# Weight-buffer handling for the seven-product feed-forward stage: combined weight forms built in place in the `wq` tiles

A Trainium2 kernel in Tile, reviewed for correctness before it was run.

## The reference

~~~python
import jax, jax.numpy as jnp
from jax import lax
import numpy as np
D_MODEL = 2048
BATCH = 1
SEQ = 512
DEPTH = 1
CHUNK = 64
Q_BLOCK = 128
D_MIX = D_MODEL
HGRN_WIDTH = D_MIX // 2
HGRN_DK = 128
HGRN_HEADS = HGRN_WIDTH // HGRN_DK
HGRN_DV = HGRN_WIDTH // HGRN_HEADS
FOX_WIDTH = D_MIX - HGRN_WIDTH
FOX_HEAD_DIM = 128
FOX_HEADS = FOX_WIDTH // FOX_HEAD_DIM
D_FF = ((8 * D_MODEL // 3 + 255) // 256) * 256
CONV_WIDTH = 3
EPS = 1e-6
FOX_GATE_BIAS_OFFSET = 2.0
IN_SIZES = (HGRN_HEADS * HGRN_DK, HGRN_HEADS * HGRN_DK, HGRN_WIDTH, HGRN_WIDTH,
            FOX_WIDTH, FOX_WIDTH, FOX_WIDTH, FOX_HEADS)
D_IN = sum(IN_SIZES)
kernel_name = "hymba_hgrn2_fox_convffn_block"
def rmsnorm(x, gain):
    x32 = x.astype(jnp.float32)
    y = x32 * lax.rsqrt(jnp.mean(x32 * x32, axis=-1, keepdims=True) + EPS) * gain.astype(jnp.float32)
    return y.astype(x.dtype)
def gla_chunkwise(q, k, v, logf):
    B, H, L, DK = q.shape
    DV = v.shape[-1]
    N = L // CHUNK
    r = lambda t: t.reshape(B, H, N, CHUNK, t.shape[-1])
    q, k, v, logf = r(q), r(k), r(v), r(logf)
    b = jnp.cumsum(logf, axis=-2)
    b_last = b[..., -1:, :]
    q_dec = q * jnp.exp(b)
    k_dec = k * jnp.exp(-b)
    k_end = k * jnp.exp(b_last - b)
    mask = jnp.tril(jnp.ones((CHUNK, CHUNK), dtype=bool))
    attn = jnp.einsum('bhnck,bhnsk->bhncs', q_dec, k_dec)
    attn = jnp.where(mask, attn, 0.0)
    o_intra = jnp.einsum('bhncs,bhnsv->bhncv', attn, v)
    chunk_decay = jnp.exp(b_last[..., 0, :])
    def step(S, xs):
        qd, ke, vv, dc = xs
        o = jnp.einsum('bhck,bhkv->bhcv', qd, S)
        S = dc[..., None] * S + jnp.einsum('bhck,bhcv->bhkv', ke, vv)
        return S, o
    xs = (jnp.moveaxis(q_dec, 2, 0), jnp.moveaxis(k_end, 2, 0),
          jnp.moveaxis(v, 2, 0), jnp.moveaxis(chunk_decay, 2, 0))
    S0 = jnp.zeros((B, H, DK, DV), jnp.float32)
    _, o_inter = lax.scan(step, S0, xs)
    o = o_intra + jnp.moveaxis(o_inter, 0, 2)
    return o.reshape(B, H, L, DV)
def hgrn2_mixer(q, f_logit, inp, g, lb, norm_gain):
    B, L, _ = q.shape
    dt = q.dtype
    heads = lambda t, d: t.reshape(B, L, HGRN_HEADS, d).transpose(0, 2, 1, 3).astype(jnp.float32)
    qh = heads(q, HGRN_DK) * (HGRN_DK ** -0.5)
    zh = heads(f_logit, HGRN_DK)
    vh = heads(inp, HGRN_DV)
    lbh = lb.astype(jnp.float32).reshape(HGRN_HEADS, HGRN_DK)[None, :, None, :]
    f = lbh + (1.0 - lbh) * jax.nn.sigmoid(zh)
    kh = 1.0 - f
    o = gla_chunkwise(qh, kh, vh, jnp.log(f))
    o = o * lax.rsqrt(jnp.mean(o * o, axis=-1, keepdims=True) + EPS) * norm_gain.astype(jnp.float32)
    o = o * jax.nn.silu(heads(g, HGRN_DV))
    return o.transpose(0, 2, 1, 3).reshape(B, L, HGRN_WIDTH).astype(dt)
def fox_mixer(q, k, v, f_logit, gate_bias):
    B, L, _ = q.shape
    dt = q.dtype
    heads = lambda t: t.reshape(B, L, FOX_HEADS, FOX_HEAD_DIM).transpose(0, 2, 1, 3)
    qh, kh, vh = heads(q), heads(k), heads(v)
    logf = jax.nn.log_sigmoid(f_logit.astype(jnp.float32) + gate_bias.astype(jnp.float32))
    c = jnp.cumsum(logf, axis=1).transpose(0, 2, 1)
    scale = FOX_HEAD_DIM ** -0.5
    kpos = jnp.arange(L)
    def one_block(blk):
        start = blk * Q_BLOCK
        qb = lax.dynamic_slice_in_dim(qh, start, Q_BLOCK, axis=2)
        cb = lax.dynamic_slice_in_dim(c, start, Q_BLOCK, axis=2)
        s = jnp.einsum('bhqd,bhkd->bhqk', qb, kh).astype(jnp.float32) * scale
        s = s + cb[..., :, None] - c[..., None, :]
        qpos = start + jnp.arange(Q_BLOCK)
        s = jnp.where(kpos[None, :] <= qpos[:, None], s, -jnp.inf)
        p = jax.nn.softmax(s, axis=-1)
        return jnp.einsum('bhqk,bhkd->bhqd', p.astype(vh.dtype), vh)
    out = lax.map(one_block, jnp.arange(L // Q_BLOCK))
    out = out.transpose(1, 0, 3, 2, 4).reshape(B, L, FOX_WIDTH)
    return out.astype(dt)
def conv_ffn(h, w_gate, w_up, conv_w, conv_b, w_down):
    L = h.shape[1]
    a = h @ w_gate
    a_pad = jnp.pad(a, ((0, 0), (CONV_WIDTH - 1, 0), (0, 0)))
    a = sum(conv_w[j] * a_pad[:, j:j + L] for j in range(CONV_WIDTH)) + conv_b
    return (jax.nn.silu(a) * (h @ w_up)) @ w_down
def setup_inputs(seed: int = 0) -> dict:
    key = jax.random.key(seed)
    ks = jax.random.split(key, 16)
    nrm = lambda k, shape, s: jax.random.normal(k, shape, jnp.float32) * s
    return {
        'x': nrm(ks[0], (BATCH, SEQ, D_MODEL), 1.0),
        'norm1_gain': 1.0 + nrm(ks[1], (DEPTH, D_MODEL), 0.02),
        'w_in': nrm(ks[2], (DEPTH, D_MODEL, D_IN), D_MODEL ** -0.5),
        'hgrn_lb_param': nrm(ks[3], (DEPTH + 1, HGRN_HEADS * HGRN_DK), 0.5),
        'hgrn_norm_gain': 1.0 + nrm(ks[4], (DEPTH, HGRN_DV), 0.02),
        'fox_gate_bias': FOX_GATE_BIAS_OFFSET + nrm(ks[5], (DEPTH, FOX_HEADS), 0.1),
        'w_out': nrm(ks[6], (DEPTH, D_MIX, D_MODEL), D_MIX ** -0.5),
        'norm2_gain': 1.0 + nrm(ks[7], (DEPTH, D_MODEL), 0.02),
        'w_ffn_gate': nrm(ks[8], (DEPTH, D_MODEL, D_FF), D_MODEL ** -0.5),
        'w_ffn_up': nrm(ks[9], (DEPTH, D_MODEL, D_FF), D_MODEL ** -0.5),
        'ffn_conv_w': nrm(ks[10], (DEPTH, CONV_WIDTH, D_FF), CONV_WIDTH ** -0.5),
        'ffn_conv_b': nrm(ks[11], (DEPTH, D_FF), 0.02),
        'w_ffn_down': nrm(ks[12], (DEPTH, D_FF, D_MODEL), D_FF ** -0.5),
        'final_norm_gain': 1.0 + nrm(ks[13], (D_MODEL,), 0.02),
    }
def reference(x, norm1_gain, w_in, hgrn_lb_param, hgrn_norm_gain, fox_gate_bias, w_out,
              norm2_gain, w_ffn_gate, w_ffn_up, ffn_conv_w, ffn_conv_b, w_ffn_down,
              final_norm_gain):
    split_points = [int(v) for v in np.cumsum(IN_SIZES)[:-1]]
    lb_all = jnp.cumsum(jax.nn.softmax(hgrn_lb_param.astype(jnp.float32), axis=0), axis=0)
    for l in range(DEPTH):
        h = rmsnorm(x, norm1_gain[l])
        proj = h @ w_in[l]
        q_a, f_a, i_a, g_a, q_b, k_b, v_b, f_b = jnp.split(proj, split_points, axis=-1)
        o_a = hgrn2_mixer(q_a, f_a, i_a, g_a, lb_all[l], hgrn_norm_gain[l])
        o_b = fox_mixer(q_b, k_b, v_b, f_b, fox_gate_bias[l])
        x = x + jnp.concatenate([o_a, o_b], axis=-1) @ w_out[l]
        h = rmsnorm(x, norm2_gain[l])
        x = x + conv_ffn(h, w_ffn_gate[l], w_ffn_up[l], ffn_conv_w[l], ffn_conv_b[l], w_ffn_down[l])
    return rmsnorm(x, final_norm_gain)
_drawn_inputs = setup_inputs
def setup_inputs(seed=0):
    import zlib
    import numpy as np
    out = dict(_drawn_inputs(seed))
    spreads = {}
    factors = {'norm1_gain': 2.73,
     'hgrn_norm_gain': 6.597,
     'fox_gate_bias': 3.868,
     'norm2_gain': 4.107,
     'ffn_conv_b': 6.111,
     'final_norm_gain': 2.776}
    for name, (base, spread) in spreads.items():
        noise = np.random.default_rng([zlib.crc32(name.encode()), seed]).standard_normal(out[name].shape)
        drawn = base * np.exp(spread * noise) if base else spread * noise
        out[name] = __import__('jax').numpy.asarray(drawn.astype(out[name].dtype))
    for name, factor in factors.items():
        out[name] = (out[name] * factor).astype(out[name].dtype)
    return out
~~~

## The kernel before

This version deadlocked:

~~~text
DeadlockException: Deadlock detected!
Tile wq_7574 (needed by I-7575, InstDMACopy from kernel.py::681) is waiting for a slot of tag 'wq' (without tag= or offset=, a tile's tag is its name) of pool 'wf' (bufs=8); all of that tag's slots are held by wq_7556, wq_7557, wq_7559, wq_7561, wq_7563, wq_7567, wq_7569, wq_7572.
If the tiles on a line above must be live at the same time, raise bufs= for their tag or give some of them another tag.
  line 951, in kernel: with tile.TileContext(nc) as tc:
~~~

~~~python
from contextlib import ExitStack, nullcontext
import concourse.bass as bass
import concourse.tile as tile
from concourse import mybir
from concourse._compat import with_exitstack
from concourse.masks import make_identity
F32 = mybir.dt.float32
F32R = mybir.dt.float32r
I32 = mybir.dt.int32
AF = mybir.ActivationFunctionType
ALU = mybir.AluOpType
AX = mybir.AxisListType
P = 128
T = 512
D = 2048
KT = D // P
NH = 8
FF = 5632
NF = FF // P
GF = 11
NG = NF // GF
EPS = 1e-6
SCALE = 128.0**-0.5
NEG = -1.0e30
RAW = 1024
LASTK = (4, 5, 3, 6, 0, 1, 7, 2, 8, 9, 10, 11, 12, 13, 14, 15)
PIECE = 512
NLATE = 4
ND = KT - NLATE
WOPEN = 4
FBW = 40
AHEAD = 2
WARM = 10
NPIECE_A = 72 * KT * P // PIECE
NPIECE_D = NF * KT * P // PIECE
QH = T // 2
KP = KT // 2
FORM = KP * P
LEAD = 2
SHIFT = 16
EVEN = 376
EVEN_CM = 24
EVEN_SM = 40
C_G1, C_G2, C_G3 = 0, 16, 32
C_LB = 48
C_HG = 64
C_CW = 65
C_CB = C_CW + 3 * NF
C_FB = C_CB + NF
N_C = C_FB + 1
@with_exitstack
def tile_hymba_block(ctx: ExitStack, tc: tile.TileContext, xT, wst, wgu, wdn, wfb, consts, out, out_t):
    nc = tc.nc
    v, s, pe, gp = nc.vector, nc.scalar, nc.tensor, nc.gpsimd
    pools = {}
    def opened(name, bufs, side="left", **kw):
        cm = tc.tile_pool(name=name, bufs=bufs, side=side, reuse_waits="tile", **kw)
        pools[name] = (cm, cm.__enter__())
        return pools[name][1]
    def closed(*names):
        for name in names:
            pools.pop(name)[0].__exit__(None, None, None)
    def shifted(n):
        opened("sh", 1).tile([P, n], F32, name="shift")
    cp = opened("cp", 1)
    sm = opened("sm", 2)
    ev = opened("ev", 1)
    ev.tile([P, EVEN_SM], F32, name="even_sm")
    mm = opened("mm", 4, space=bass.MemoryType.PSUM)
    mx = opened("mx", 4, space=bass.MemoryType.PSUM)
    pa = opened("pa", 32)
    wr = opened("wr", 2)
    wp = opened("wp", 4)
    even = opened("even", 1, "right")
    even.tile([P, EVEN], F32, name="even")
    cm = opened("cm", 1, "right")
    cm.tile([P, EVEN_CM], F32, name="even_cm")
    po = opened("po", 34, "right")
    px = opened("px", 16, "right")
    def A(dt=F32):
        return pa.tile([P, T], dt, name="at", tag="a")
    def O(dt=F32, shape=(P, T)):
        return po.tile(list(shape), dt, name="ot", tag="o")
    def X():
        return px.tile([P, T], F32, name="xt", tag="x")
    def MM():
        return mm.tile([P, T], F32, name="mmt", tag="mm")
    def MX():
        return mx.tile([P, T], F32, name="mxt", tag="mx")
    def f32(ap):
        return ap.bitcast(F32)
    con = cp.tile([P, N_C], F32, name="con")
    s.dma_start(out=con, in_=consts)
    ones = cp.tile([P, P], F32, name="ones")
    gp.memset(ones, 1.0)
    lead = sm.tile([P, 1], F32, name="lead")
    s.activation(lead, ones[:, 0:1], AF.Copy)
    warm = MX()
    for _ in range(WARM):
        pe.matmul(warm[:, 0:P], lhsT=ones, rhs=ones, start=True, stop=True)
    ident = cp.tile([P, P], F32, name="ident")
    make_identity(nc, ident)
    onesd = cm.tile([P, P], F32R, name="onesd")
    gp.memset(f32(onesd), 1.0 / P)
    epst = cp.tile([P, 1], F32, name="epst")
    gp.memset(epst, EPS)
    causal = cm.tile([P, P], F32, name="causal")
    gp.memset(causal, 1.0)
    gp.affine_select(out=causal, in_=causal, compare_op=ALU.is_ge, fill=0.0, base=0,
                     pattern=[[1, P]], channel_multiplier=-1)
    cmask = cm.tile([P, P], F32, name="cmask")
    gp.memset(cmask, 0.0)
    gp.affine_select(out=cmask, in_=cmask, compare_op=ALU.is_ge, fill=NEG, base=0,
                     pattern=[[-1, P]], channel_multiplier=1)
    class Stream:
        def __init__(self, src, npiece, wr, wp):
            self.src, self.npiece, self.wr, self.wp = src, npiece, wr, wp
            self.n = 0
            self.made = 0
            self.parts = {}
            self.pool = None
        def make(self):
            piece = self.made
            self.made += 1
            r, roff = divmod(piece * PIECE, RAW)
            if roff == 0:
                self.raw = self.wr.tile([P, RAW], F32, name="raw", tag="raw")
                width = PIECE if r == 0 else RAW
                for c in range(0, RAW, width):
                    nc.sync.dma_start(out=self.raw[:, c:c + width], in_=self.src[r, :, c:c + width])
            if self.pool is None:
                hi = self.wp.tile([P, PIECE], F32R, name="whi", tag="whi")
                lo = self.wp.tile([P, PIECE], F32R, name="wlo", tag="wlo")
            else:
                hi, lo = self.pool(F32R), self.pool(F32R)
            src = self.raw[:, roff:roff + PIECE]
            queue_ends[:] = [s.activation(hi, src, AF.Copy),
                             v.tensor_tensor(lo, src, f32(hi), op=ALU.subtract)]
            self.parts[piece] = (hi, lo)
        def piece(self, ahead):
            piece, off = divmod(self.n * P, PIECE)
            while self.made <= min(piece + ahead, self.npiece - 1):
                self.make()
            self.parts = {p: x for p, x in self.parts.items() if p >= piece}
            return *self.parts[piece], off
        def block(self, ahead=AHEAD):
            hi, lo, off = self.piece(ahead)
            self.n += 1
            return hi[:, off:off + P], lo[:, off:off + P]
        def four(self, ahead=AHEAD):
            hi, lo, _ = self.piece(ahead)
            self.n += 4
            return hi, lo
    queue_ends = []
    ws = Stream(wst, NPIECE_A, wr, wp)
    side = []
    def run(e):
        while e[1] <= 0:
            n = next(e[0], None)
            if n is None:
                side.remove(e)
                break
            e[1] = n
    def start(gen):
        side.append([gen, 0])
        run(side[-1])
    def step():
        for e in list(side):
            e[1] -= 1
            run(e)
    def finish():
        while side:
            step()
    last_mm = []
    def mms(ps, blocks, hs, first=True, last=True, ts=slice(0, T)):
        n = len(blocks)
        for i, (k, a, b) in enumerate(blocks):
            xh, xl = hs[k]
            pe.matmul(ps, lhsT=a, rhs=xh[:, ts], start=(first and i == 0), stop=False)
            pe.matmul(ps, lhsT=a, rhs=xl[:, ts], start=False, stop=False)
            last_mm[:] = [pe.matmul(ps, lhsT=b, rhs=xh[:, ts], start=False, stop=(last and i == n - 1))]
    def unit(ps, ks, hs, first=True, last=True):
        for i, k in enumerate(ks):
            mms(ps, [(k, *ws.block())], hs, first and i == 0, last and i == len(ks) - 1)
            step()
    def split(src, new, scale=None):
        hi, lo = new(F32R), new(F32R)
        if scale is None:
            s.activation(hi, src, AF.Copy)
            v.tensor_tensor(lo, src, f32(hi), op=ALU.subtract)
        else:
            s.activation(hi, src, AF.Copy, scale=scale)
            v.scalar_tensor_tensor(lo, src, scale, f32(hi), op0=ALU.mult, op1=ALU.subtract)
        return hi, lo
    def square_acc(acc, src, first, eng=v):
        if first:
            s.activation(acc, src, AF.Square)
        else:
            sq = sm.tile([P, T], F32, name="sq", tag="sq")
            sq = sq[:, 0:src.shape[1]]
            s.activation(sq, src, AF.Square)
            eng.tensor_tensor(acc, acc, sq, op=ALU.add)
    def rms_stats(accs, put, gap, behind=False):
        n = accs[0].shape[1]
        m = n // P
        yield gap
        st = MX()
        with tc.issue_after(last_mm[0].ins) if behind else nullcontext():
            for i in range(m):
                for j, acc in enumerate(accs):
                    pe.matmul(st[:, i:i + 1], lhsT=acc[:, i * P:(i + 1) * P], rhs=ones[:, 0:1],
                              start=(j == 0), stop=(j == len(accs) - 1))
        va = sm.tile([P, 4], F32, name="va")[:, 0:m]
        v.tensor_scalar(va, st[:, 0:m], 1.0 / D, EPS, op0=ALU.mult, op1=ALU.add)
        sd = sm.tile([P, 4], F32, name="sd")[:, 0:m]
        s.activation(sd, va, AF.Sqrt)
        r0 = sm.tile([P, 4], F32, name="r0")[:, 0:m]
        v.reciprocal(r0, sd)
        u = sm.tile([P, 4], F32, name="u")[:, 0:m]
        for i in range(m):
            r = r0[:, i:i + 1]
            v.tensor_scalar(u[:, i:i + 1], r, r, va[:, i:i + 1], op0=ALU.mult, op1=ALU.mult)
        v.tensor_scalar(u, u, -0.5, 1.5, op0=ALU.mult, op1=ALU.add)
        dg = sm.tile([P, T], F32, name="dg", tag="sq")[:, 0:n]
        for i in range(m):
            v.tensor_scalar(dg[:, i * P:(i + 1) * P], ident, u[:, i:i + 1], r0[:, i:i + 1],
                            op0=ALU.mult, op1=ALU.mult)
        yield gap
        bc = MX()
        pe.matmul(bc[:, 0:n], lhsT=ones, rhs=dg, start=True, stop=True)
        put(u, r0, bc[:, 0:n])
    hs = []
    acc1 = O()
    def load_x(k):
        xk = X()
        nc.sync.dma_start(out=xk, in_=xT[k * P:(k + 1) * P, :])
        hs.append(split(xk, A, con[:, C_G1 + k:C_G1 + k + 1]))
        return xk
    def v_unit(first=False):
        pss = [MM() for _ in range(4)]
        for k in range(KT):
            if first:
                before(k)
            hi, lo = ws.four(0 if first and k < 8 else AHEAD)
            xh, xl = hs[k]
            for i in range(4):
                ts = slice(i * P, (i + 1) * P)
                pe.matmul(pss[i], lhsT=xh[:, ts], rhs=hi, start=(k == 0), stop=False)
                pe.matmul(pss[i], lhsT=xl[:, ts], rhs=hi, start=False, stop=False)
                pe.matmul(pss[i], lhsT=xh[:, ts], rhs=lo, start=False, stop=(k == KT - 1))
                step()
            if first:
                after(k)
        return pss
    def v_out(pss):
        vt = []
        for i in range(4):
            t = X()
            if i % 2 == 0:
                s.activation(t, pss[i], AF.Copy, scale=rt1[:, i:i + 1])
            else:
                v.tensor_scalar_mul(t, pss[i], rt1[:, i:i + 1])
            vt.append(t)
        return vt
    def v_out_split(pss):
        vt = []
        for i in range(3):
            hi = px.tile([P, T], F32R, name="xt", tag="x")
            s.activation(hi, pss[i], AF.Copy, scale=rt1[:, i:i + 1])
            lo = px.tile([P, T], F32R, name="xt", tag="x")
            v.scalar_tensor_tensor(lo, pss[i], rt1[:, i:i + 1], f32(hi), op0=ALU.mult, op1=ALU.subtract)
            vt.append((hi, lo))
        t = X()
        v.tensor_scalar_mul(t, pss[3], rt1[:, 3:4])
        vt.append(t)
        return vt
    rt1 = cp.tile([P, 4], F32, name="rt1")
    R = cp.tile([P, T], F32, name="R", tag="R")
    def put1(u, r0, bc):
        v.tensor_tensor(rt1, u, r0, op=ALU.mult)
        s.activation(R, bc, AF.Copy)
    def before(k):
        for j in range(max(2 * k - 1, 0), min(2 * k + 1, KT)):
            xs.append(load_x(j))
        if k == 12:
            start(rms_stats([acc1], put1, 7))
    def after(k):
        js = range(16 * (k - 5) // 7, 16 * (k - 4) // 7) if 5 <= k < 12 else []
        if js:
            with tc.issue_after(queue_ends[0].ins), tc.issue_after(queue_ends[1].ins):
                for j in js:
                    square_acc(acc1, xs[j], j == 0)
    xs = []
    vts = v_out(v_unit(True))
    lbp = con[:, C_LB:C_LB + 16].rearrange("p (r h) -> p r h", r=2)
    lmx = cp.tile([P, NH], F32, name="lmx")
    v.tensor_tensor(lmx, lbp[:, 0, :], lbp[:, 1, :], op=ALU.max)
    le = cp.tile([P, 2, NH], F32, name="le")
    for r in range(2):
        v.tensor_tensor(le[:, r, :], lbp[:, r, :], lmx, op=ALU.subtract)
    s.activation(le, le, AF.Exp)
    v.tensor_tensor(lmx, le[:, 0, :], le[:, 1, :], op=ALU.add)
    v.reciprocal(lmx, lmx)
    lb = cp.tile([P, NH], F32, name="lb")
    v.tensor_tensor(lb, le[:, 0, :], lmx, op=ALU.mult)
    lc = cp.tile([P, NH], F32, name="lc")
    v.tensor_tensor(lc, le[:, 1, :], lmx, op=ALU.mult)
    nlc = cp.tile([P, NH], F32, name="nlc")
    v.tensor_scalar_mul(nlc, lc, -1.0)
    fst = O()
    gp.memset(fst, 0.0)
    scl = {}
    for nm in ("qm", "qi", "km", "ke"):
        scl[nm] = [cm.tile([P, 4, 2], F32, name=f"s{nm}{b}") for b in range(2)]
        for b in range(2):
            gp.memset(scl[nm][b], 1.0)
    oo = {}
    def until(st, name):
        while name not in st:
            yield 1
    def project(st, name):
        ps = MM()
        unit(ps, range(KT), hs)
        st[name] = ps
    def hgrn_mix(h, vt, st):
        hd = h % 4
        vs = slice(hd * P, (hd + 1) * P)
        yield from until(st, "z")
        z = O()
        v.tensor_tensor(z, st["z"], R, op=ALU.mult)
        s.activation(z, z, AF.Sigmoid)
        f = O()
        v.tensor_scalar(f, z, lc[:, h:h + 1], lb[:, h:h + 1], op0=ALU.mult, op1=ALU.add)
        v.tensor_scalar(z, z, nlc[:, h:h + 1], lc[:, h:h + 1], op0=ALU.mult, op1=ALU.add)
        fv = f.rearrange("p (c t) -> p c t", t=64)
        fs = fst.rearrange("p (c t) -> p c t", t=64)
        v.tensor_copy(fs[:, :, 0:1], fv[:, :, 0:1])
        v.memset(fv[:, :, 0:1], 0.0)
        e = O()
        v.tensor_tensor_scan(e, f, fst, 0.0, op0=ALU.mult, op1=ALU.add)
        ei = O()
        for b in range(2):
            v.reciprocal(ei[:, b * 256:(b + 1) * 256], e[:, b * 256:(b + 1) * 256])
        ev = e.rearrange("p (c b t) -> p c b t", b=2, t=64)
        eiv = ei.rearrange("p (c b t) -> p c b t", b=2, t=64)
        sq, si, sk, se = (scl[n][h % 2] for n in ("qm", "qi", "km", "ke"))
        v.tensor_copy(sq[:, :, 0:1], eiv[:, :, 0, 63:64])
        v.tensor_copy(si[:, :, 1:2], ev[:, :, 0, 63:64])
        v.tensor_copy(sk[:, :, 0:1], ev[:, :, 0, 63:64])
        v.tensor_tensor(se[:, :, 0:1], ev[:, :, 0, 63:64], ev[:, :, 1, 63:64], op=ALU.mult)
        v.tensor_copy(se[:, :, 1:2], ev[:, :, 1, 63:64])
        v.tensor_tensor(z, z, ei, op=ALU.mult)
        def scaled(src, sc):
            t = O()
            v.tensor_tensor(t.rearrange("p (c b t) -> p c b t", b=2, t=64),
                            src.rearrange("p (c b t) -> p c b t", b=2, t=64),
                            sc.unsqueeze(3).broadcast_to([P, 4, 2, 64]), op=ALU.mult)
            return t
        ke = scaled(z, se)
        km = scaled(z, sk)
        yield from until(st, "q")
        q = O()
        v.scalar_tensor_tensor(q, st["q"], SCALE, R, op0=ALU.mult, op1=ALU.mult)
        v.tensor_tensor(q, q, e, op=ALU.mult)
        qm = scaled(q, sq)
        qi = scaled(q, si)
        at = O()
        gp.memset(at, 0.0)
        yield 3
        pt = MX()
        for c in range(3):
            pe.transpose(pt[:, c * P:(c + 1) * P], ke[:, c * P:(c + 1) * P], ident)
        ket = O()
        s.activation(ket[:, 0:3 * P], pt[:, 0:3 * P], AF.Copy)
        yield 5
        pat = MX()
        for c in range(4):
            c0 = c * P
            pe.matmul(pat[:, c0 + 64:c0 + P], lhsT=km[:, c0:c0 + P], rhs=qm[:, c0 + 64:c0 + P],
                      start=True, stop=True)
            pe.matmul(pat[0:64, c0:c0 + 64], lhsT=km[:, c0:c0 + 64], rhs=qm[:, c0:c0 + 64], start=True, stop=True)
        av = at.rearrange("p (c t) -> p c t", t=P)
        pv = pat.rearrange("p (c t) -> p c t", t=P)
        ci = causal.bitcast(I32)
        for n, ts in ((P, slice(64, P)), (64, slice(0, 64))):
            v.copy_predicated(av[0:n, :, ts], ci[0:n, ts].unsqueeze(1).broadcast_to([n, 4, 64]), pv[0:n, :, ts])
        psu = MX()
        for c in range(3):
            pe.matmul(psu[:, c * P:(c + 1) * P], lhsT=ket[:, c * P:(c + 1) * P], rhs=vt[c][:, vs],
                      start=True, stop=True)
        S = O()
        s.activation(S[:, 0:P], psu[:, 0:P], AF.Copy)
        for c in range(1, 3):
            v.scalar_tensor_tensor(S[:, c * P:(c + 1) * P], S[:, (c - 1) * P:c * P], se[:, c, 0:1],
                                   psu[:, c * P:(c + 1) * P], op0=ALU.mult, op1=ALU.add)
        yield 6
        pout = MX()
        for c in range(4):
            cs = slice(c * P, (c + 1) * P)
            pe.matmul(pout[:, cs], lhsT=vt[c][:, vs], rhs=at[:, cs], start=True, stop=(c == 0))
            if c:
                pe.matmul(pout[:, cs], lhsT=S[:, (c - 1) * P:c * P], rhs=qi[:, cs], start=False, stop=True)
        osq = O()
        s.activation(osq, pout, AF.Square)
        parts = split(osq, O)
        yield 6
        pms = MX()
        for i, part in enumerate(parts):
            pe.matmul(pms, lhsT=onesd, rhs=part, start=(i == 0), stop=(i == 1))
        rs = O()
        s.activation(rs, pms, AF.Sqrt, bias=epst)
        for b in range(2):
            v.reciprocal(rs[:, b * 256:(b + 1) * 256], rs[:, b * 256:(b + 1) * 256])
        o = O()
        v.scalar_tensor_tensor(o, pout, con[:, C_HG:C_HG + 1], rs, op0=ALU.mult, op1=ALU.mult)
        yield from until(st, "gate")
        v.tensor_tensor(o, o, st["gate"], op=ALU.mult)
        oo[h] = o
    def hgrn_gate(st):
        yield from until(st, "g")
        g = O()
        v.tensor_tensor(g, st["g"], R, op=ALU.mult)
        sg = O()
        s.activation(sg, g, AF.Sigmoid)
        v.tensor_tensor(g, g, sg, op=ALU.mult)
        st["gate"] = g
    def hgrn(h, vt):
        st = {}
        start(hgrn_gate(st))
        start(hgrn_mix(h, vt, st))
        for name in "zqg":
            project(st, name)
    sel = cm.tile([FBW, NH], F32R, name="sel")
    cq = cm.tile([P, 4, NH], F32, name="cq")
    wfs, c2 = [], []
    def gate_weights():
        gp.memset(f32(sel), 0.0)
        s.activation(sel[0:NH], ident[0:NH, 0:NH], AF.Copy)
        s.activation(sel[32:FBW], ident[32:FBW, 32:FBW], AF.Copy)
        for i in range(2):
            raw = sm.tile([P, 8, NH], F32, name="wf")
            gp.dma_start(out=raw, in_=wfb[:, 8 * i:8 * i + 8])
            wf = O(F32R, (P, 8, FBW))
            gp.memset(f32(wf), 0.0)
            s.activation(wf[:, :, 0:NH], raw, AF.Copy)
            v.tensor_tensor(wf[:, :, 32:FBW], raw, f32(wf[:, :, 0:NH]), op=ALU.subtract)
            wfs.append(wf)
    def O8():
        return O(F32, (NH, T))
    def gates_mix(pf):
        lx = O8()
        s.activation(lx, pf[32:FBW], AF.Copy)
        v.tensor_tensor(lx, lx, pf[0:NH], op=ALU.add)
        yield 1
        v.tensor_tensor(lx, lx, R[0:NH], op=ALU.mult)
        yield 1
        v.tensor_scalar(lx, lx, con[0:NH, C_FB:C_FB + 1], None, op0=ALU.add)
        yield 1
        ex = O8()
        v.scalar_tensor_tensor(ex, lx, -1.0, lx, op0=ALU.mult, op1=ALU.max)
        yield 1
        s.activation(ex, ex, AF.Exp, scale=-1.0)
        v.tensor_scalar(lx, lx, 0.0, None, op0=ALU.min)
        yield 1
        dn = O8()
        v.tensor_scalar(dn, ex, 2.0, None, op0=ALU.add)
        yield 1
        v.reciprocal(dn, dn)
        yield 1
        v.tensor_tensor(ex, ex, dn, op=ALU.mult)
        yield 1
        s2 = O8()
        v.tensor_tensor(s2, ex, ex, op=ALU.mult)
        yield 1
        v.tensor_scalar_mul(dn, s2, 1.0 / 17)
        yield 1
        for n in (15, 13, 11, 9, 7, 5, 3):
            v.scalar_tensor_tensor(dn, dn, 1.0 / n, s2, op0=ALU.add, op1=ALU.mult)
            yield 1
        v.scalar_tensor_tensor(dn, dn, 1.0, ex, op0=ALU.add, op1=ALU.mult)
        yield 1
        v.scalar_tensor_tensor(lx, dn, -2.0, lx, op0=ALU.mult, op1=ALU.add)
        yield 1
        v.memset(dn, 1.0)
        yield 1
        cc = O8()
        v.tensor_tensor_scan(cc, dn, lx, 0.0, op0=ALU.mult, op1=ALU.add)
        yield 1
        yield 12
        pcq = MX()
        for i in range(4):
            pe.transpose(pcq[:, i * NH:(i + 1) * NH], cc[:, i * P:(i + 1) * P], ident[0:NH, 0:NH])
        c = O(F32R, (FBW, T))
        gp.memset(f32(c), 0.0)
        s.activation(c[0:NH], cc, AF.Copy)
        v.tensor_tensor(c[32:FBW], cc, f32(c[0:NH]), op=ALU.subtract)
        s.activation(cq, pcq[:, 0:4 * NH].rearrange("p (i h) -> p i h", h=NH), AF.Copy)
        c2.append(c)
    def gates():
        pf = MM()
        for k in range(KT):
            for i in range(2):
                pe.matmul(pf[0:FBW], lhsT=wfs[k // 8][:, k % 8], rhs=hs[k][i],
                          start=(k == 0 and i == 0), stop=(k == KT - 1 and i == 1))
        start(gates_mix(pf))
    for h in range(4):
        hgrn(h, vts)
    vts = v_out(v_unit())
    for h in range(4, 8):
        if h == 6:
            gate_weights()
        hgrn(h, vts)
    gates()
    def fox_mix(h, vt, st):
        hd = h % 4
        vs = slice(hd * P, (hd + 1) * P)
        yield from until(st, "k")
        kk = O()
        v.tensor_tensor(kk, st["k"], R, op=ALU.mult)
        kh, kl = split(kk, O)
        yield 4
        pcb = MX()
        pe.matmul(pcb, lhsT=sel[:, h:h + 1].broadcast_to([FBW, P]), rhs=c2[0], start=True, stop=True)
        cb = O()
        s.activation(cb, pcb, AF.Copy)
        yield from until(st, "q")
        q = O()
        v.scalar_tensor_tensor(q, st["q"], SCALE, R, op0=ALU.mult, op1=ALU.mult)
        qh, ql = split(q, O)
        pts = [(O(F32R), O(F32R)) for _ in range(3)]
        last = sm.tile([P, P], F32, name="last")
        def scores(i):
            n = (i + 1) * P
            sp = MX()
            if i == 0:
                pe.matmul(sp[:, 0:n], lhsT=q[:, 0:n], rhs=kk[:, 0:n], start=True, stop=True)
            else:
                mms(sp[:, 0:n], [(0, qh[:, i * P:n], ql[:, i * P:n])], [(kh, kl)], ts=slice(0, n))
            t = O()
            v.scalar_tensor_tensor(t[:, 0:n], sp[:, 0:n], cq[:, i, h:h + 1], cb[:, 0:n],
                                   op0=ALU.add, op1=ALU.subtract)
            v.tensor_tensor(t[:, i * P:n], t[:, i * P:n], cmask, op=ALU.add)
            nm = sm.tile([P, 1], F32, name="nm")
            v.reduce_max(nm, t[:, 0:n], axis=AX.X, negate=True)
            rs = sm.tile([P, 1], F32, name="rs")
            s.activation(t[:, 0:n], t[:, 0:n], AF.Exp, bias=nm, accum_out=rs)
            v.reciprocal(rs, rs)
            v.tensor_scalar_mul(t[:, 0:n], t[:, 0:n], rs)
            return t
        def turn(i, t):
            n = (i + 1) * P
            pp = MX()
            for j in range(i + 1):
                pe.transpose(pp[:, j * P:(j + 1) * P], t[:, j * P:(j + 1) * P], ident)
            for j in range(i + 1):
                src = pp[:, j * P:(j + 1) * P]
                if j == 3:
                    s.activation(last, src, AF.Copy)
                else:
                    cs = slice(i * P, n)
                    s.activation(pts[j][0][:, cs], src, AF.Copy)
                    v.tensor_tensor(pts[j][1][:, cs], src, f32(pts[j][0][:, cs]), op=ALU.subtract)
        yield 6
        ts = []
        for i in range(4):
            ts.append(scores(i))
            yield 3
            if i >= 1:
                turn(i - 1, ts[i - 1])
        yield 7
        turn(3, ts[3])
        yield 5
        pout = MX()
        for j in range(3):
            hi, lo = vt[j]
            mms(pout[:, j * P:T], [(0, hi[:, vs], lo[:, vs])], [pts[j]], first=(j == 0), last=False,
                ts=slice(j * P, T))
        pe.matmul(pout[:, 3 * P:T], lhsT=vt[3][:, vs], rhs=last, start=False, stop=True)
        o = O()
        s.activation(o, pout, AF.Copy)
        oo[NH + h] = o
    def fox(h, vt):
        st = {}
        start(fox_mix(h, vt, st))
        for name in "kq":
            project(st, name)
    for half in range(2):
        vts = v_out_split(v_unit())
        for h in range(4 * half, 4 * half + 4):
            fox(h, vts)
    dr = opened("dr", 1, space=bass.MemoryType.DRAM)
    x1d = dr.tile([KT, P, T], F32, name="x1d")
    actd = dr.tile([NF, 2, P, T], F32, name="actd")
    os_ = {}
    pss = [MM() for _ in range(WOPEN)]
    for ps in pss:
        for k in range(KT - 1):
            if k not in os_:
                os_[k] = split(oo[k], A)
            unit(ps, [k], os_, first=(k == 0), last=False)
    finish()
    os_[KT - 1] = split(oo[KT - 1], A)
    closed("px", "po", "cm")
    tt = opened("tt", 1, "right")
    xr = opened("xr", 1, "right")
    NAMES = ("b11", "n1", "b21", "n2", "b22", "n4", "t3")
    forms = {n: [] for n in NAMES}
    acc2 = tt.tile([P, T], F32, name="acc2")
    def form_tiles(pool, name, j):
        return [pool.tile([P, QH], F32R, name=f"{name}{c}{j}") for c in "hl"]
    early = {(n, j): form_tiles(tt, n, j) for n in NAMES[::-1] for j in range(KP - 1)[::-1]}
    def form(name, j, src):
        hi, lo = early[name, j] if j < KP - 1 else form_tiles(tl, name, j)
        s.activation(hi, src, AF.Copy)
        v.tensor_tensor(lo, src, f32(hi), op=ALU.subtract)
        forms[name].append((hi, lo))
    def temp():
        return xr.tile([P, QH], F32, name="tq", tag="tq", bufs=2)
    def first_forms(j, ha):
        b11, b12 = ha[:, 0:QH], ha[:, QH:T]
        form("b11", j, b11)
        n1 = temp()
        v.tensor_tensor(n1, b11, b12, op=ALU.subtract)
        form("n1", j, n1)
        return n1
    def other_forms(j, ha, hb, n1):
        b12, b21, b22 = ha[:, QH:T], hb[:, 0:QH], hb[:, QH:T]
        form("b21", j, b21)
        n2 = temp()
        v.scalar_tensor_tensor(n2, n1, -1.0, b22, op0=ALU.mult, op1=ALU.subtract)
        form("n2", j, n2)
        form("b22", j, b22)
        v.tensor_tensor(n2, n2, b21, op=ALU.add)
        form("n4", j, n2)
        t3 = temp()
        v.tensor_tensor(t3, b22, b12, op=ALU.subtract)
        form("t3", j, t3)
    hg = []
    def x1_out(d, ps):
        t = xr.tile([P, T], F32, name="xr", tag="xr")
        gp.dma_start(out=t, in_=xT[d * P:(d + 1) * P, :])
        v.tensor_tensor(t, t, ps, op=ALU.add)
        nc.sync.dma_start(out=x1d[d], in_=t)
        square_acc(acc2, t, d == 0)
        g = xr.tile([P, T], F32, name="hg", tag="hg", bufs=2)
        s.activation(g, t, AF.Copy, scale=con[:, C_G2 + d:C_G2 + d + 1])
        hg.append(g)
        if d == KT - 2:
            return
        if d == KT - 1:
            other_forms(KP - 1, hg[-2], hg[-1], n1_last)
        elif d % 2:
            other_forms(d // 2, hg[d - 1], hg[d], first_forms(d // 2, hg[d - 1]))
    for d, ps in enumerate(pss):
        unit(ps, [KT - 1], os_, first=False)
        x1_out(d, ps)
    for d in range(WOPEN, KT):
        ps = MM()
        unit(ps, range(KT) if d < KT - 1 else LASTK, os_)
        if d < KT - 1:
            x1_out(d, ps)
    closed("wp", "wr", "pa")
    tl = opened("tl", 1)
    n1_last = first_forms(KP - 1, hg[-1])
    R2 = cp.tile([P, T], F32, name="R2", tag="R")
    nR2 = tl.tile([P, T], F32, name="nR2")
    def put2(u, r0, bc):
        s.activation(R2, bc, AF.Copy)
        s.activation(nR2, bc, AF.Copy, scale=-1.0)
    wf = opened("wf", 8)
    shifted(SHIFT)
    wh = opened("wh", LEAD + 2)
    ORDER = ("a11", "s1", "a12", "s2", "s4", "a22", "s3")
    raw = {}
    def W():
        return wf.tile([P, FORM], F32, name="wq", tag="wq")
    def load(f, name, q, q2=None):
        if (f, name) not in raw:
            raw[f, name] = W()
        t = raw[f, name]
        nc.sync.dma_start(out=t, in_=wgu[f, q])
        if q2 is not None:
            gp.dma_start(out=t, in_=wgu[f, q2], accum_op=ALU.add)
    def loads(f):
        if f == 0:
            raw[f, "s3"] = W()
            load(f, "a11", 2)
            load(f, "s1", 0)
            load(f, "a22", 1)
            load(f, "a12", 3)
            load(f, "s3", 0, 2)
        else:
            load(f, "a11", 2)
            load(f, "s1", 0, 1)
            load(f, "a12", 3)
            load(f, "a22", 1)
            load(f, "s3", 0, 2)
    def add(f, name, x, y):
        t = raw[f, name] = W()
        v.tensor_tensor(t, raw[f, x], raw[f, y], op=ALU.add)
    ready = {}
    def prepare(g):
        f, i = divmod(g, 7)
        if f >= NF or g in ready:
            return
        if i == 0 and f + 1 < NF:
            loads(f + 1)
        name = ORDER[i]
        if (f, name) == (0, "s1"):
            v.tensor_tensor(raw[f, name], raw[f, name], raw[f, "a22"], op=ALU.add)
        if name == "s1":
            add(f, "s2", "s1", "a11")
        if name == "s2":
            add(f, "s4", "s2", "a12")
        t = raw[f, name]
        hi = wh.tile([P, FORM], F32R, name="fhi", tag="fhi")
        lo = wh.tile([P, FORM], F32R, name="flo", tag="flo")
        s.activation(hi, t, AF.Copy)
        v.tensor_tensor(lo, t, f32(hi), op=ALU.subtract)
        ready[g] = (hi, lo)
    def product(g, ps, first=True):
        prepare(g + LEAD)
        hi, lo = ready.pop(g)
        rhs = forms[NAMES[g % 7]]
        for j in range(KP):
            a, b = hi[:, j * P:(j + 1) * P], lo[:, j * P:(j + 1) * P]
            th, tl = rhs[j]
            kw = {"skip_group_check": not first}
            pe.matmul(ps, lhsT=a, rhs=th, start=(first and j == 0), stop=False, **kw)
            pe.matmul(ps, lhsT=a, rhs=tl, start=False, stop=False, **kw)
            last_mm[:] = [pe.matmul(ps, lhsT=b, rhs=th, start=False, stop=(j == KP - 1), **kw)]
            step()
    def half(pool):
        return pool.tile([P, QH], F32, name="pq", tag="mm" if pool is mm else "mx")
    def G(name, shape=(P, T), dt=F32):
        return gt.tile(list(shape), dt, name=name, tag=name)
    def glu(f):
        cw = con[:, C_CW + 3 * f:C_CW + 3 * f + 3]
        g = 7 * f
        L, H = slice(0, QH), slice(QH, T)
        x, y, z, w = half(mm), half(mx), half(mm), half(mx)
        p1, p5, u2, u3 = (G(n, (P, QH)) for n in ("p1", "p5", "u2", "u3"))
        a, uu = G("a"), G("uu")
        product(g, x)
        s.activation(p1, x, AF.Copy)
        product(g + 1, z)
        s.activation(p5, z, AF.Copy)
        product(g + 2, x, first=False)
        s.activation(a[:, L], x, AF.Copy)
        product(g + 3, y)
        v.tensor_tensor(u2, p1, y, op=ALU.add)
        product(g + 4, z, first=False)
        v.tensor_tensor(a[:, H], u2, z, op=ALU.add)
        product(g + 5, w)
        product(g + 6, y, first=False)
        v.tensor_tensor(u3, p1, y, op=ALU.add)
        v.tensor_tensor(uu[:, H], u3, p5, op=ALU.add)
        v.tensor_tensor(uu[:, L], u3, w, op=ALU.subtract)
        v.tensor_tensor(a, a, R2, op=ALU.mult)
        t = G("t")
        s.activation(t, a, AF.Identity, scale=cw[:, 2:3], bias=con[:, C_CB + f:C_CB + f + 1])
        v.scalar_tensor_tensor(t[:, 1:T], a[:, 0:T - 1], cw[:, 1:2], t[:, 1:T], op0=ALU.mult, op1=ALU.add)
        v.scalar_tensor_tensor(t[:, 2:T], a[:, 0:T - 2], cw[:, 0:1], t[:, 2:T], op0=ALU.mult, op1=ALU.add)
        v.tensor_tensor(uu, uu, nR2, op=ALU.mult)
        s.activation(t, t, AF.Silu)
        v.tensor_tensor(uu, uu, t, op=ALU.mult)
        hi, lo = G("ah", dt=F32R), G("al", dt=F32R)
        s.activation(hi, uu, AF.Copy)
        v.tensor_tensor(lo, uu, f32(hi), op=ALU.subtract)
        for i, part in enumerate((hi, lo)):
            nc.sync.dma_start(out=actd[f, i], in_=f32(part))
    loads(0)
    for g in range(LEAD):
        prepare(g)
    x1_out(KT - 1, ps)
    closed("xr")
    gt = opened("gt", 1)
    start(rms_stats([acc2], put2, 4 * KP, behind=True))
    for f in range(NF):
        glu(f)
    closed("gt", "wh", "sh", "wf", "tl", "tt")
    yp = opened("yp", 8)
    wr = opened("wr", 3)
    wp = opened("wp", 4)
    pq = opened("pq", 50, "right")
    py = opened("py", 22, "right")
    ws = Stream(wdn, NPIECE_D, wr, wp)
    def Q(dt=F32):
        return pq.tile([P, T], dt, name="qt", tag="q")
    def O():
        return py.tile([P, T], F32, name="ot", tag="o")
    def A():
        return yp.tile([P, T], F32, name="yt", tag="y")
    X = O
    def acts_of(f):
        parts = (Q(F32R), Q(F32R))
        for i, part in enumerate(parts):
            gp.dma_start(out=f32(part), in_=actd[f, i])
        return parts
    acts = [acts_of(f) for f in range(GF)]
    x1 = []
    for d in range(KT):
        t = X()
        gp.dma_start(out=t, in_=x1d[d])
        x1.append(t)
    for g in range(NG - 1):
        nxt = []
        for d in range(KT):
            ps = MX()
            unit(ps, range(GF), acts)
            v.tensor_tensor(x1[d], x1[d], ps, op=ALU.add)
            if d < GF:
                nxt.append(acts_of((g + 1) * GF + d))
        acts = nxt
    x1t, g3 = [], O()
    def turn_late():
        dg = sm.tile([P, T], F32, name="dg", tag="sq")
        for j in range(NLATE):
            v.tensor_scalar_mul(dg[:, j * P:(j + 1) * P], ident, con[:, C_G3 + ND + j:C_G3 + ND + j + 1])
        for i in range(4):
            pt = MX()
            for j in range(NLATE):
                pe.transpose(pt[:, j * P:(j + 1) * P], x1[ND + j][:, i * P:(i + 1) * P], ident)
            t = O()
            s.activation(t, pt, AF.Copy)
            x1t.append(t)
            yield 3
        pg = MX()
        pe.matmul(pg, lhsT=ones, rhs=dg, start=True, stop=True)
        s.activation(g3, pg, AF.Copy)
    start(turn_late())
    acc3 = O()
    for d in range(ND):
        ps = MX()
        unit(ps, range(GF), acts)
        v.tensor_tensor(x1[d], x1[d], ps, op=ALU.add)
        square_acc(acc3, x1[d], d == 0)
        if d == ND - 2:
            ws.pool = Q
    late = [ws.four() for _ in range(GF)]
    part = sm.tile([P, 4], F32, name="part")
    def sums3():
        yield 5
        st = MX()
        for i in range(4):
            pe.matmul(st[:, i:i + 1], lhsT=acc3[:, i * P:(i + 1) * P], rhs=ones[:, 0:1], start=True, stop=True)
        v.tensor_scalar(part, st[:, 0:4], 1.0 / D, EPS, op0=ALU.mult, op1=ALU.add)
    def gained(i):
        ys = {}
        for d in range(0, ND, 4):
            ys[d] = A().rearrange("p (j t) -> p j t", j=4)
            for j in range(4):
                s.activation(ys[d][:, j], x1[d + j][:, i * P:(i + 1) * P], AF.Copy,
                             scale=con[:, C_G3 + d + j:C_G3 + d + j + 1])
        return ys
    def norm(i, ps, ys, gap):
        ts = slice(i * P, (i + 1) * P)
        z = x1t[i]
        v.tensor_tensor(z, z, ps, op=ALU.add)
        sq = A()
        va, sd, r, u = (sm.tile([P, 1], F32, name=n, tag=n) for n in ("va", "sd", "r0", "u"))
        s.activation(sq, z, AF.Square, accum_out=va)
        v.tensor_scalar(va, va, 1.0 / D, part[:, i:i + 1], op0=ALU.mult, op1=ALU.add)
        s.activation(sd, va, AF.Sqrt)
        v.reciprocal(r, sd)
        v.tensor_scalar(u, r, r, va, op0=ALU.mult, op1=ALU.mult)
        v.tensor_scalar(u, u, -0.5, 1.5, op0=ALU.mult, op1=ALU.add)
        dg = sm.tile([P, P], F32, name="dg", tag="sq")
        v.tensor_scalar(dg, ident, u, r, op0=ALU.mult, op1=ALU.mult)
        v.tensor_tensor(u, u, r, op=ALU.mult)
        v.scalar_tensor_tensor(z, z, u, g3, op0=ALU.mult, op1=ALU.mult)
        nc.sync.dma_start(out=out_t[ts, :], in_=z)
        if gap:
            yield gap
        bc = MX()[:, 0:P]
        pe.matmul(bc, lhsT=ones, rhs=dg, start=True, stop=True)
        for d, y in ys.items():
            v.tensor_tensor(y, y, bc.unsqueeze(1).broadcast_to([P, 4, P]), op=ALU.mult)
            nc.sync.dma_start(out=out[d * P:(d + 4) * P, ts].rearrange("(j p) t -> p j t", p=P), in_=y)
    start(sums3())
    for i in range(4):
        ys = gained(i)
        ps = MX()
        for k, (hi, lo) in enumerate(late):
            xh, xl = (x[:, i * P:(i + 1) * P] for x in acts[k])
            pe.matmul(ps, lhsT=xh, rhs=hi, start=(k == 0), stop=False)
            pe.matmul(ps, lhsT=xl, rhs=hi, start=False, stop=False)
            pe.matmul(ps, lhsT=xh, rhs=lo, start=False, stop=(k == GF - 1))
            step()
        start(norm(i, ps, ys, 6 if i < 3 else 0))
    finish()
    closed("py", "pq", "wp", "wr", "yp", "even", "dr", "mx", "mm", "ev", "sm", "cp")
def _weights(w_in, w_out, w_gate, w_up, w_down):
    import numpy as np
    def cols(w, c0, n):
        return w[:, c0:c0 + n].reshape(-1, P, n).transpose(1, 0, 2).reshape(P, -1)
    W = 1024
    parts = []
    for half in range(2):
        parts.append(cols(w_in, 2 * W + half * 512, 512))
        for h in range(4 * half, 4 * half + 4):
            parts += [cols(w_in, c * W + h * P, P) for c in (1, 0, 3)]
    for half in range(2):
        parts.append(cols(w_in, 6 * W + half * 512, 512))
        for h in range(4 * half, 4 * half + 4):
            parts += [cols(w_in, c * W + h * P, P) for c in (5, 4)]
    last = D - P
    parts += [cols(w_out[:last], d * P, P) for d in range(WOPEN)]
    parts += [cols(w_out[last:], d * P, P) for d in range(WOPEN)]
    parts += [cols(w_out, d * P, P) for d in range(WOPEN, KT - 1)]
    order = np.concatenate([np.arange(k * P, (k + 1) * P) for k in LASTK])
    parts.append(cols(w_out[order], last, P))
    head, parts = parts, []
    for g in range(NG):
        rows = w_down[g * GF * P:(g + 1) * GF * P]
        nd = KT if g + 1 < NG else ND
        parts += [cols(rows, d * P, P) for d in range(nd)]
        parts += [cols(rows, nd * P, D - nd * P)] if nd < KT else []
    def rows_of(parts):
        n = sum(p.shape[1] for p in parts) // RAW
        flat = np.concatenate(parts, axis=1)
        return np.ascontiguousarray(flat.reshape(P, n, RAW).transpose(1, 0, 2))
    wgu = np.stack([w.reshape(KP, 2, P, NF, P).transpose(3, 1, 2, 0, 4) for w in (w_up, w_gate)], axis=1)
    return rows_of(head), np.ascontiguousarray(wgu.reshape(NF, 4, P, FORM)), rows_of(parts)
def kernel(**inputs):
    import numpy as np
    import concourse.bacc as bacc
    from concourse.bass_utils import run_bass_kernel_spmd
    a = {k: np.asarray(x) for k, x in inputs.items()}
    w_in = a["w_in"][0]
    wst, wgu, wdn = _weights(w_in, a["w_out"][0], a["w_ffn_gate"][0], a["w_ffn_up"][0], a["w_ffn_down"][0])
    arrays = {
        "xT": np.ascontiguousarray(a["x"][0].T),
        "wst": wst, "wgu": wgu, "wdn": wdn,
        "wfb": np.ascontiguousarray(w_in[:, 7168:7176].reshape(KT, P, NH).transpose(1, 0, 2)),
    }
    con = np.zeros((P, N_C), np.float32)
    con[:, C_G1:C_G1 + 16] = a["norm1_gain"][0].reshape(KT, P).T
    con[:, C_G2:C_G2 + 16] = a["norm2_gain"][0].reshape(KT, P).T
    con[:, C_G3:C_G3 + 16] = a["final_norm_gain"].reshape(KT, P).T
    con[:, C_LB:C_LB + 16] = a["hgrn_lb_param"].reshape(2, NH, P).transpose(2, 0, 1).reshape(P, 16)
    con[:, C_HG] = a["hgrn_norm_gain"][0]
    con[:, C_CW:C_CW + 3 * NF] = a["ffn_conv_w"][0].reshape(3, NF, P).transpose(2, 1, 0).reshape(P, 3 * NF)
    con[:, C_CB:C_CB + NF] = a["ffn_conv_b"][0].reshape(NF, P).T
    con[0:NH, C_FB] = a["fox_gate_bias"][0]
    arrays["consts"] = con
    nc = bacc.Bacc("TRN2", target_bir_lowering=False, num_devices=1)
    aps = [nc.dram_tensor(n, arrays[n].shape, F32, kind="ExternalInput").ap() for n in ("xT", "wst", "wgu", "wdn", "wfb", "consts")]
    y = nc.dram_tensor("yT", (ND * P, T), F32, kind="ExternalOutput").ap()
    yt = nc.dram_tensor("y", (T, NLATE * P), F32, kind="ExternalOutput").ap()
    with tile.TileContext(nc) as tc:
        tile_hymba_block(tc, *aps, y, yt)
    r = run_bass_kernel_spmd(nc, [arrays], core_ids=[0])
    return np.concatenate([r.results[0]["yT"].T, r.results[0]["y"]], axis=1)[None]
~~~

## The change

The feed-forward stage computes gate and up projections with a seven-product Winograd scheme, whose weight combinations `s2` and `s4` previously took two further `wq` tiles per block. The change builds `s2` in the tile of `a11`, then `s4` in the tile of `s2`, each after the old contents have been split into `hi` and `lo`. A block then needs five `wq` tiles instead of seven. The next block's loads can proceed within the eight slots, and the arithmetic stays the same.

~~~diff
--- before.py
+++ after.py
@@ -694,11 +694,11 @@
             load(f, "s1", 0, 1)
             load(f, "a12", 3)
             load(f, "a22", 1)
             load(f, "s3", 0, 2)
-    def add(f, name, x, y):
-        t = raw[f, name] = W()
-        v.tensor_tensor(t, raw[f, x], raw[f, y], op=ALU.add)
+    def add(f, name, into, y):
+        t = raw[f, name] = raw.pop((f, into))
+        v.tensor_tensor(t, t, raw[f, y], op=ALU.add)
     ready = {}
     def prepare(g):
         f, i = divmod(g, 7)
         if f >= NF or g in ready:
@@ -707,18 +707,18 @@
             loads(f + 1)
         name = ORDER[i]
         if (f, name) == (0, "s1"):
             v.tensor_tensor(raw[f, name], raw[f, name], raw[f, "a22"], op=ALU.add)
-        if name == "s1":
-            add(f, "s2", "s1", "a11")
-        if name == "s2":
-            add(f, "s4", "s2", "a12")
         t = raw[f, name]
         hi = wh.tile([P, FORM], F32R, name="fhi", tag="fhi")
         lo = wh.tile([P, FORM], F32R, name="flo", tag="flo")
         s.activation(hi, t, AF.Copy)
         v.tensor_tensor(lo, t, f32(hi), op=ALU.subtract)
         ready[g] = (hi, lo)
+        if name == "s1":
+            add(f, "s2", "a11", "s1")
+        if name == "s2":
+            add(f, "s4", "s2", "a12")
     def product(g, ps, first=True):
         prepare(g + LEAD)
         hi, lo = ready.pop(g)
         rhs = forms[NAMES[g % 7]]
~~~

## The check

The check is the build for the chip, then a run in the instruction-level simulator with its race detector on. The run must end, and the outputs must be finite and agree with the reference within bounds. The ways it can end:

A. it passes
B. a data race: two accesses to the same memory (SBUF, PSUM or DRAM) that nothing orders, a PSUM bank conflict among them
C. a semaphore race: a wait that different increments can meet, or an increment or clear that is not ordered with a wait and can change what the wait sees
D. deadlock or hang: instructions wait on each other for ever, whether the build finds the cycle, the simulator stops, or the run times out
E. NaN or inf turns up in an output or on the way
F. wrong values: finite, but they differ from the reference by more than the check allows
G. a read of memory that was never written or still holds another tile's data, or an access out of bounds
H. the build refuses the kernel: no space, an operand or instruction that the hardware rules do not allow, or a check of the builder such as low-precision accumulation
I. the chip stops the program with an error

## The review, before the run

**Slots of `wq` (the reported deadlock).** `loads(0)` takes 5 of 8 slots. `loads(1)`, called in `prepare(0)`, takes 3 more.
- The fourth tile, `a22` of block 1, waits for a release. Previously every release of block 0 hung on `s2` or `s4`, which needed slots later in the tag's order.
- Now `s1` is free after `add(f, "s2", "a11", "s1")` in `prepare(1)`, so `a22` gets its slot.
- `a12` is free after `add(f, "s4", "s2", "a12")` in `prepare(3)`, so `s3` gets its slot.
- `fhi` and `flo` have `LEAD + 2` = 4 slots, so `prepare(0..3)` needs no matmul to finish.
- For later f, all five tiles of f-1 are released by `prepare(7f-1)`. The last two loads of f+1 need only `prepare(7f+1)` and `prepare(7f+3)`, which do not depend on f+1. The cycle is closed.

**In-place writes.** `a11` is split at i=0 and overwritten at i=1. `s2` is split at i=3 and overwritten afterwards. Both readers of each split precede the overwrite in code, and Tile orders the write after them. `pop` removes a key that is never looked up again. The accumulating DMAs follow their plain loads on the same tile, and Tile orders those as well.

**Algebra.** With up = U and gate = G: s1=U1+U2, s2=s1+G1, s4=s2+G2, s3=U1+G1. The forms n1=-T1, n2=-T2 and n4=-T4, together with `nR2`, restore the signs. Swapping the operands of one addition changes nothing.

**PSUM.** x, z (`mm`) and y, w (`mx`) each have their own bank. Each second product uses `first=False` after a closed first group. By the Trainium skill's "PSUM — Partial Sum Buffer", it adds where the written bits are still set. `st` and `bc` fit the remaining `mx` slots.

**Space.** No pool size changes, and the earlier version reached slot scheduling.

**R2 and nR2, the place that deserves the least trust.** Only `put2` writes them, and only from `start(rms_stats([acc2], put2, 4 * KP, behind=True))`. The generator yields `gap` twice before `put`.
- KP is 8, so the gap is 32, and `put2` runs at step 64.
- `product` calls `step()` once per j, which is 8 steps. `glu` runs seven products, which is 56 steps. `prepare`, `loads` and `x1_out` never step, and `side` was emptied by `finish()`.
- `glu(0)` therefore issues `v.tensor_tensor(a, a, R2, op=ALU.mult)` at step 56, and later the multiply by `nR2`. Both come before any write to those tiles.
- The write arrives at the end of the first product of `glu(1)`. Tile orders it after the read, as a write after a read, so reordering cannot rescue it.

The first use of the generator shows that both gaps must fit. With gap 7, `put1` runs at step 14 of the 16 steps left from k=12. Here 64 does not fit in 56.

R2 shares tag `"R"` in `cp` (bufs=1) with the mixer's R, so its bytes still hold R's data. nR2 lies in `tl`, over the memory of closed pools. The simulator refuses these `v.tensor_tensor` reads of bytes that belong to an earlier tile.

The earlier version stopped in scheduling at `loads(1)`, so this read was never executed. Two alternatives remain. The scheduler might trip over a tile whose first access is a read, or an unguarded read might give finite garbage in block 0.

**Checked and safe.** `gt` tags with bufs=1 only serialise successive `glu` calls. The `actd` writes precede their reads in the down phase. `ready` is popped once per g.

Chances: A 17, B 2, C 1, D 12, E 4, F 4, G 52, H 7, I 1.

Forecast: G

## The result

The version read memory that it had not written, or went out of bounds.

~~~text
RuntimeError: Attempt to read data for sbuf tensor R2_7544 (id: 1422) accessed memory that's potentially conflicting with
  - R_130 (line 278, id: 16)
~~~

## The repair

A later version passed the same check. Against the failing version:

~~~diff
--- before.py
+++ after.py
@@ -225,7 +225,7 @@
         for i in range(m):
             v.tensor_scalar(dg[:, i * P:(i + 1) * P], ident, u[:, i:i + 1], r0[:, i:i + 1],
                             op0=ALU.mult, op1=ALU.mult)
-        yield gap
+        yield min(gap, 8)
         bc = MX()
         pe.matmul(bc[:, 0:n], lhsT=ones, rhs=dg, start=True, stop=True)
         put(u, r0, bc[:, 0:n])
~~~

## Why

**The fault.** `glu(0)` reads `R2` before any instruction has written it. The only writer of `R2` and `nR2` is `put2`, which `rms_stats` calls at its end. The generator is started just before the loop over `glu`:

`start(rms_stats([acc2], put2, 4 * KP, behind=True))`

With `KP` = 8 the gap is 32. `start` runs the generator to its first `yield gap`. After 32 calls of `step()` it emits the statistics and reaches the second `yield gap`. After 32 more it emits `bc` and calls `put`, so `put2` runs at step 64.

`product` calls `step()` once for each `j` in `range(KP)`, which is 8 steps. `glu` issues seven products, so 56 steps pass before this line:

`v.tensor_tensor(a, a, R2, op=ALU.mult)`

The read stands at step 56 and the write at step 64, in the last step of the first product of `glu(1)`. In code order the first read of `R2` therefore precedes its first write. Tile takes dependencies from code order, so the read has no writer to wait for and the write is ordered behind it.

**The message.** `R2` is made with `cp.tile([P, T], F32, name="R2", tag="R")`, and `R` has the same tag in the same pool with `bufs=1`. Both have the same bytes. Counting from the repair's hunk header, line 278 is `R = cp.tile([P, T], F32, name="R", tag="R")`, which matches `R_130 (line 278, id: 16)`. The bytes read as `R2` still belonged to `R`.

**Relation to the change.** The edit to `add` and `prepare` did not create this fault; neither the start call nor `rms_stats` is in its diff. The earlier version was stopped at build by the `wq` deadlock. Its waiting DMA, at line 681, is consistent with the fourth tile of `loads(1)`: five tiles of `loads(0)` and three of `loads(1)` fill the eight slots. The in-place edit freed `s1` and `a12` early enough to remove that cycle. The simulator then reached the older fault.

**The repair.** The one changed line is `yield min(gap, 8)`. The call with 32 now waits 32 + 8 = 40 steps, so `put2` runs in the last step of the fifth product of `glu(0)`, 16 steps before the read. The call with gap 7 keeps 7 and still ends at step 14 of the 16 steps left from `k == 12`.

This is a cure, not a silencing. The write now precedes every read in code, Tile orders the reads after it, and the version passed the whole check, values included. The same move covers `nR2`, which `put2` also writes and `glu(0)` reads later. Since nothing else changed, the passing run also clears the in-place `wq` handling.

**Not settled.** The message does not name the reading instruction. That it is the read in `glu(0)` follows from the code, because `glu(1)` and later read after `put2`. No run shows the premature read of `nR2`, since the first error ended the run.

## On a chip

By the code and the message, a chip would also do harm: nothing in the instruction stream guards the read, so block 0 would be scaled by the old `R` (and by whatever lay under `nR2`), and its 128 of 5632 feed-forward channels would feed wrong values into the output. No skill page covers this exact case, and it was not run on a chip.

## The review in hindsight

The review was right in letter and in cause. The deciding step was to count the generator's waiting against the steps available: "`glu(0)` therefore issues `v.tensor_tensor(a, a, R2, op=ALU.mult)` at step 56", against "`put2` runs at step 64". It checked that nothing else steps in between, and that Tile would keep the late write behind the early read.

It also tied `R2` to `R` through the shared tag `"R"` with bufs=1, which is the conflict the tool printed. Noting that the earlier version stopped at `loads(1)` explained how a fault in unchanged lines could still be new to the check.

It closed the slot count of `wq` and the in-place writes as safe, and the repaired version, which keeps them, confirms that. No real flaw shows. The 17 left on passing was generous once 64 against 56 had been worked out.

## What to carry to other kernels

When a change removes a deadlock found at build, review the code that the run will now reach for the first time, not only the changed lines. Where a generator's delayed steps produce a value for the main sequence, add up all its gaps and compare the sum with the steps issued before the first reader. Tile orders accesses by code order, so a read written ahead of its producer is not rescued. A tile that takes the slot of an earlier one of its tag can then read the earlier one's bytes.
